# A change to a kernel

A Trainium2 kernel in raw Bass. Each change is traced through the code before it is run; then its result is given, and at the end why.

## The inputs

From the reference program:

~~~python
D_MODEL = 1024
BATCH = 1
SEQ = 1024
DEPTH = 2
CTX_LEN = 256
GRID_W = 64
D_MIX = D_MODEL
N_GROUPS = 4
GROUP_W = D_MIX // N_GROUPS
HEAD_DIM = 64
GROUP_HEADS = GROUP_W // HEAD_DIM
NORM_EPS = 1e-6
CONV_W = GROUP_W
MLA_HEADS = GROUP_HEADS
MLA_NOPE = HEAD_DIM
MLA_ROPE = HEAD_DIM // 2
MLA_QK = MLA_NOPE + MLA_ROPE
MLA_V = HEAD_DIM
MLA_W = MLA_HEADS * MLA_V
KV_RANK = D_MODEL // 8
ROPE_BASE = 10000.0
Q_BLOCK = 128
RWKV_HEADS = GROUP_HEADS
RWKV_N = HEAD_DIM
RWKV_W = GROUP_W
DECAY_LORA = 64
ICLR_LORA = 64
GATE_LORA = 128
RWKV_GN_EPS = 64e-5
RET_HEADS = GROUP_HEADS
RET_DK = HEAD_DIM
RET_DV = HEAD_DIM
RET_W = GROUP_W
RET_CHUNK = 128
RET_THETA_BASE = 10000.0
N_EXP = 16
CAP_FACTOR = 2
EXP_FF = D_MODEL
COLS_CONV = 3 * CONV_W
COLS_MLA = MLA_HEADS * MLA_QK + KV_RANK + MLA_ROPE
COLS_RWKV = 3 * RWKV_W + DECAY_LORA + ICLR_LORA + GATE_LORA
COLS_RET = 4 * RET_W
IN_COLS = COLS_CONV + COLS_MLA + COLS_RWKV + COLS_RET
~~~

The reference program's inputs, by name, type and shape:

~~~text
x: float32 [1, 1024, 1024]
c: float32 [1, 1024]
ctx: float32 [1, 256, 1024]
c_ctx: float32 [1024]
w_ada: float32 [2, 1024, 6144]
b_ada: float32 [2, 6144]
g_norm1: float32 [2, 1024]
g_norm2: float32 [2, 1024]
w_in: float32 [2, 1024, 3360]
w_out: float32 [2, 1024, 1024]
conv_w: float32 [2, 3, 256]
g_out_conv: float32 [2, 256]
g_kv_norm: float32 [2, 128]
w_uk: float32 [2, 128, 256]
w_uv: float32 [2, 128, 256]
g_q_norm: float32 [2, 96]
g_k_norm: float32 [2, 96]
g_out_mla: float32 [2, 256]
rwkv_mu: float32 [2, 1024]
rwkv_w0: float32 [2, 2, 256]
rwkv_w2: float32 [2, 2, 64, 256]
rwkv_a0: float32 [2, 2, 256]
rwkv_a2: float32 [2, 2, 64, 256]
rwkv_g2: float32 [2, 128, 256]
rwkv_k_k: float32 [2, 256]
rwkv_k_a: float32 [2, 256]
rwkv_r_k: float32 [2, 256]
g_ln_x: float32 [2, 256]
g_ret_norm: float32 [2, 256]
w_router: float32 [2, 1024, 16]
b_router: float32 [2, 16]
w_gate: float32 [2, 16, 1024, 1024]
w_up: float32 [2, 16, 1024, 1024]
w_down: float32 [2, 16, 1024, 1024]
~~~

## The kernel

This version passes the check below. Parts that the changes do not touch are left out, as marked.

~~~python
from contextlib import ExitStack
import numpy as np
import concourse.bass as bass
from concourse import mybir
ALU = mybir.AluOpType
ACT = mybir.ActivationFunctionType
F32 = mybir.dt.float32
I32 = mybir.dt.int32
U32 = mybir.dt.uint32
AX_X = mybir.AxisListType.X
P = 128
D = 1024
KT = D // P
CTX, SEQ = 256, 1024
T = CTX + SEQ
NT = T // P
NCT = CTX // P
# ... lines 18 to 20 left out
GW = 256
HD = 64
H = 4
QK = 96
C_MLA, C_RWKV, C_RET = 768, 1312, 2336
W_MLA, W_RET = 544, 1024
NE, FF = 16, 1024
CAPX, CAPC = 2 * SEQ // NE, 2 * CTX // NE
CH = 64
LEVELS = 6
DB = 16
TOP = (4, 5)
LWC = -float(np.exp(-0.5))
# ... lines 34 to 40 left out
    def up(self, n=1):
        self.made += n
        return self.sem, n
    def at(self, k):
        return self.sem, self.base + k
# ... lines 46 to 64 left out
def linker(eng, sig):
    def link(ins):
        ins.then_inc(*sig.up())
        eng.wait_ge(sig.sem, sig.made)
    return link
def constants():
    f = np.float32
    i = np.arange(P)
# ... lines 73 to 79 stand in the diff
        nlev[:, 0, s] = -((b % 2 == 1) & (a == b - 1)).astype(f)
        nlev[:, 1, s] = -((a % 2 == 1) & (b == a - 1)).astype(f)
    spread = np.zeros((P, DB, P), f)
    for n in range(DB):
        spread[:, n] = (i[:, None] % DB == n) & (i[:, None] // DB == i[None, :] // DB)
# ... lines 85 to 87 left out
    dmask = (i[:, None] % CH // DB == j[None, :] // DB).astype(f)
# ... lines 89 to 106 left out
    reset = np.ones((P, T), f)
# ... lines 108 to 123 left out
    out = dict(sel=np.tile(np.eye(32, dtype=f), (4, 1)), ident=np.eye(P, dtype=f), flip=np.ascontiguousarray(np.eye(P, dtype=f)[::-1]), ones=np.ones((P, P), f), blk=blk, masks=masks.reshape(P, -1),
               nlev=nlev.reshape(P, -1), spread=spread.reshape(P, -1), dsel=dsel, dmask=dmask, reset=reset, dmat=dmat.reshape(P, -1), xi=xi.reshape(P, -1),
               zeta=zeta.reshape(P, -1), gdec=gdec, rope_m=rm.reshape(SEQ, -1), rope_r=rr.reshape(SEQ, -1))
    return {k: np.ascontiguousarray(v.astype(f)) for k, v in out.items()}
class Bufs:
    def __init__(self, nc, ctx, stage):
        self.nc, self.ctx, self.stage = nc, ctx, stage
    def __call__(self, name, shape, dt=F32):
        return self.ctx.enter_context(self.nc.sbuf_tensor(f"{self.stage}_{name}", shape, dt))
# ... lines 133 to 138 left out
MOD_LOADS = KT
class ModRows:
    def __init__(self, nc, g, I, sb, blocks, bank, ring):
        self.nc, self.g, self.I, self.blocks, self.bank, self.ring = nc, g, I, blocks, bank, ring
# ... lines 143 to 146 left out
        sg = g.sg
        self.w_in, self.b_in = [sg(f"mod_in{i}") for i in range(ring)], [sg(f"mod_bias_in{b}") for b in range(len(blocks))]
        self.summed, self.used, self.ready, self.stored = sg("mod_mm"), sg("mod_used"), sg("mod_ready"), sg("stored")
    def load_bias(self, sp, b):
        l, c0 = self.blocks[b]
# ... lines 152 to 154 left out
    def load(self, sp, j):
        l, c0 = self.blocks[j // MOD_LOADS]
# ... lines 157 to 174 left out
    def store(self, sp, b):
        l, c0 = self.blocks[b]
        sp.wait_ge(*self.used.at(b + 1))
        for q in range(4):
            sp.dma_start(self.g.mod[l, :, c0 + 512 * q:c0 + 512 * q + 512], self.rows[32 * q:32 * q + 2, b]).then_inc(*self.stored.up(16))
# ... lines 180 to 184 left out
def stage_project(nc, g, I, l, M, need_ctx):
    sg, ps, hT, yT = g.sg, g.ps, g.hT, g.yT
# ... lines 187 to 197 left out
    for n, (c0, wd, kind, o) in enumerate(groups):
# ... lines 199 to 205 left out
    units = [x[1:] for x in items if x[0] == "unit"]
# ... lines 207 to 213 left out
    A_, B_, C_, D_ = range(4)
    P1, P2, P6, P5, P7, P4, P3 = range(1, 8)
    C11, C22, C21, C12 = range(1, 5)
    T1, T2, T3, T4 = range(1, 5)
    S1, S2, S3, S4 = range(1, 5)
    with ExitStack() as cx:
        sb = Bufs(nc, cx, f"p{l}")
        w = [first_weights(g), sb("w", [P, KT, 512])]
        S = sb("S", [P, 3, 4, SEQ // 2])
        TW = sb("T", [P, 4, 4, 256])
# ... lines 224 to 565 left out
    sg, ps, hT = g.sg, g.ps, g.hT
    QT, KTr, V = S["QT"], S["KT"], S["V"]
    w = mla_weights(g)
    HALF = W_MLA // 2
    LAT = slice(384, 512)
    with ExitStack() as cx:
        sb = Bufs(nc, cx, f"m{l}")
# ... lines 573 to 602 left out
        G = sb("G", [P, 2, KT])
# ... lines 604 to 727 left out
                def x_out(t):
                    act.wait_ge(*xtr.at(2 * t + 1))
                    if t == 0:
                        act.wait_ge(*xcd.at(n_coef))
                    s = 1 if t < NCT else 0
                    for k in range(4):
                        ins = nc.scalar.activation(hT[:, k, t * P:(t + 1) * P], ps[:, XB, k * P:(k + 1) * P],
                                                   ACT.Identity, bias=mc[:, s, 0, k:k + 1], scale=G[:, s, k:k + 1])
                    ins.then_inc(*xea.up())
# ... lines 737 to 829 left out
                def x_out(t):
                    dve.wait_ge(*xtr.at(2 * t + 2))
                    s = 1 if t < NCT else 0
                    for k in range(4, 8):
                        ins = nc.vector.tensor_scalar(hT[:, k, t * P:(t + 1) * P], ps[:, XB, (k - 4) * P:(k - 3) * P],
                                                      G[:, s, k:k + 1], mc[:, s, 0, k:k + 1], ALU.mult, ALU.add)
                    ins.then_inc(*xed.up())
# ... lines 837 to 977 left out
    sg, ps, yT = g.sg, g.ps, g.yT
# ... lines 979 to 981 left out
    units = [(t, h, NCT if t < NCT else NT) for t in qtiles for h in range(H)]
# ... lines 983 to 998 left out
        sb = Bufs(nc, cx, f"a{l}")
# ... lines 1000 to 1031 left out
                def turn(u, i):
                    n = place[u, i]
                    if i == 0:
                        pe.wait_ge(*ex.at(u + 1))
                    if n:
                        turned_out(pe, n - 1)
                    k0, nk = turn_groups(u)[i]
                    for k in range(nk):
                        ins = nc.tensor.transpose(ps[:, TB, k * P:(k + 1) * P], pr[:, u % NP, (k0 + k) * P:(k0 + k + 1) * P], g.ident)
                    ins.then_inc(*tg.up())
                def values(k):
                    turned_out(pe, place[2 * k + 1, len(turn_groups(2 * k + 1)) - 1])
                    if k:
                        pe.wait_ge(*ote.at(k))
                        pe.wait_ge(*od.at(k))
                    if k >= 3:
                        pe.wait_ge(*ye.at((k - 1) // 2))
                    nk = units[2 * k][2]
                    for kt in range(nk):
                        for h in range(2):
                            ins = nc.tensor.matmul(ps[HD * h:HD * h + HD, OB, 0:P], V[:, kt, units[2 * k + h][1]], pt[:, k % 2, h, kt],
                                                   start=(kt == 0), stop=(kt == nk - 1))
                    ins.then_inc(*pv.up())
# ... lines 1055 to 1142 left out
def stage_retention(nc, g, I, l, R_rwkv, need_ctx):
    sg, ps, yT = g.sg, g.ps, g.yT
    t_first = 0 if need_ctx else NCT
    with ExitStack() as cx:
        sb = Bufs(nc, cx, f"r{l}")
# ... lines 1148 to 1156 left out
        G = sb("G", [P, NT, GW])
# ... lines 1158 to 1173 left out
        with nc.Block() as block:
# ... lines 1175 to 1279 left out
            def _(pe):
# ... lines 1281 to 1288 left out
                def sums(t):
# ... lines 1290 to 1294 left out
                    for d in range(2):
                        for h in range(H):
                            hp, c = slice(HD * (h % 2), HD * (h % 2) + HD), h // 2 * P + HD * (h % 2)
# ... lines 1298 to 1306 left out
        sg.settle(stage_over=False)
# ... lines 1308 to 1313 left out
        with nc.Block() as block:
# ... lines 1315 to 1318 left out
            def _(pe):
                def scores(n):
                    ts = slice(tiles[n] * P, (tiles[n] + 1) * P)
                    if n >= 2:
                        pe.wait_ge(*ptd.at(n - 1))
                    for h in range(H):
                        hp = slice(HD * (h % 2), HD * (h % 2) + HD)
# ... lines 1326 to 1329 left out
                def outputs(n):
                    t, b = tiles[n], OB[n % 2]
                    ts = slice(t * P, (t + 1) * P)
# ... lines 1333 to 1343 left out
                def turned(n):
# ... lines 1345 to 1361 left out
            def _(dve):
# ... lines 1363 to 1375 left out
                def gated(n):
# ... lines 1377 to 1382 left out
                    nc.vector.tensor_tensor(on_, on_, G[:, tiles[n]], ALU.mult).then_inc(*od.up())
# ... lines 1384 to 1394 left out
            def _(pool):
                def state(n):
# ... lines 1397 to 1401 left out
                    nc.gpsimd.tensor_tensor(new, old, gd[:].unsqueeze(2).broadcast_to([P, 2, P]), ALU.mult).then_inc(*decayed.up())
# ... lines 1403 to 1414 left out
            def _(act):
                def put_out(n):
                    t = tiles[n]
                    act.wait_ge(*ytr.at(n + 1))
                    for i in range(2):
                        ins = nc.scalar.activation(yT[:, 6 + i, t * P:(t + 1) * P], ps[:, TB[n % 2], i * P:(i + 1) * P], ACT.Copy,
                                                   scale=gr[:, i:i + 1])
# ... lines 1422 to 1436 left out
def stage_rwkv_prep(nc, g, I, l, R, p):
    sg, ps, M = g.sg, g.ps, R["M"]
    A, G, E, KK, KS = *(R[n] for n in ("A", "G", "E", "KK")), R["KS"][p]
# ... lines 1440 to 1443 left out
    KR, BK, ET, tiny = R["KR"], R["BK"], R["ET"], R["tiny"]
    TD, dsel = R["TD"], R["dsel"]
# ... lines 1446 to 1448 left out
    bkd, dm, cd, rm, ru, rs = ([sg(f"rw_{n}{d}") for d in range(2)] for n in ("bkd", "dmm", "cmp", "spr", "rmul", "rsub"))
    def step(d, n):
        j = n if d == 0 else DB - 1 - n
        return j, slice(j + 1, DB) if d == 0 else slice(0, j)
    sqd, wm, am, ssm, acted, gxd, gd, exd, chain = (sg(n) for n in ("sq_done", "rw_wm", "rw_am", "rw_ssm", "evac_a", "rw_gx",
# ... lines 1454 to 1462 stand in the diff
            sp.dma_start(R["reset"][:], g.C["reset"]).then_inc(*small.up(16))
# ... lines 1464 to 1470 stand in the diff
            sp.wait_ge(*masks_in.at(64 if p == 0 else 16))
            sp.wait_ge(*small.at(32))
        @block.tensor
        def _(pe):
            def product(b, lhsT, rhs, spans):
# ... lines 1476 to 1493 stand in the diff
            cx, xx = SPANS[:1], SPANS[1:]
            product(0, *decay[0], cx)
            product(1, *decay[0], xx).then_inc(*wm.up())
# ... lines 1497 to 1507 left out
            product(0, g.blk, KK, cx).then_inc(*ssm.up())
            pe.wait_ge(*lnd.at(1))
            for d in range(2):
                pe.wait_ge(*bkd[d].at(1))
                for n in range(NB):
                    h, t = n % 2, n // 2
                    hp = slice(HD * h, HD * h + HD)
                    for c in range(4):
# ... lines 1516 to 1525 stand in the diff
                    if n == 0:
                        pe.wait_ge(*cd[d].at(1))
                    if n >= 2:
# ... lines 1529 to 1536 stand in the diff
                for (t0, tw, _), b in zip(allv, banks):
                    ins = nc.scalar.activation(dst[:, t0:t0 + tw], bank(ps, b, tw), ACT.Sigmoid, bias=bias)
                ins.then_inc(*acted.up())
            def affine(d, n):
                act.wait_ge(*acted.at(n))
                nc.scalar.activation(E[d][:], A[d][:], ACT.Identity, bias=R["oka"][:, p:p + 1], scale=R["ka"][:, p:p + 1]).then_inc(*kad.up())
            act.wait_ge(*wm.at(1))
            sigmoid(SG[0], (0, 1), R["w0"][:, 0, p:p + 1])
            nc.scalar.activation(KK[:], k, ACT.Square, scale=R["kk"][:, p:p + 1]).then_inc(*sqd.up())
# ... lines 1546 to 1558 left out
            nc.scalar.activation(KS[:], KS[:], ACT.Exp, scale=-0.5).then_inc(*g.rq.up())
            for d in range(2):
                act.wait_ge(*gxd.at(d + 1))
# ... lines 1562 to 1575 stand in the diff
            dve.wait_ge(*small.at(32))
            for d in range(2):
                nc.vector.tensor_copy(TD[:, d], dsel[:, 0:DB].unsqueeze(1).broadcast_to([P, NB, DB]))
            for d in range(2):
                dve.wait_ge(*acted.at(2 * d + 1))
                scan = nc.vector.tensor_tensor_scan(G[d][:], R["reset"][:], SG[d][:], 0.0, ALU.mult, ALU.add)
# ... lines 1582 to 1587 left out
                if d == 0:
                    nc.vector.tensor_tensor(GX[d][:], G[d][:], SG[d][:], ALU.subtract).then_inc(*gxd.up())
                else:
# ... lines 1591 to 1594 left out
                    nc.vector.tensor_tensor(G[d][:], GX[d][:], SG[d][:], ALU.add).then_inc(*gd.up())
            for d in range(2):
                dve.wait_ge(*kad.at(d + 1))
                nc.vector.tensor_tensor(E[d][:], E[d][:], k, ALU.mult).then_inc(*ed.up())
            dve.wait_ge(*g.rq.at(1))
            nc.vector.scalar_tensor_tensor(KK[:], k, R["kk"][:, p:p + 1], KS[:], ALU.mult, ALU.mult).then_inc(*kkd.up())
            dve.wait_ge(*kkd.at(1))
            dve.wait_ge(*ed.at(2))
            for d in range(2):
                nc.vector.tensor_tensor(A[d][:], A[d][:], KK[:], ALU.mult).then_inc(*akd.up())
# ... lines 1605 to 1613 stand in the diff
                for c, b in enumerate(DBANKS[d]):
                    a = slice(c * NT, c * NT + NT)
                    blocks = ps[:, b, 0:32 * NT].rearrange("p (b u n) -> p b u n", u=2, n=DB)
                    link(nc.vector.tensor_scalar(AD[:, d, a], blocks[:, :, 0], dsel[:, DB:DB + 1], None, ALU.mult))
                    ins = nc.vector.scalar_tensor_tensor(AD[:, d, a], blocks[:, :, 1], dsel[:, DB + 1:DB + 2], AD[:, d, a], ALU.mult, ALU.add)
# ... lines 1619 to 1621 left out
            for n in range(DB - 1):
                for d in range(2):
# ... lines 1624 to 1628 left out
                    nc.vector.tensor_tensor(TP[:, d, :, cols], ps[:, RING[d][n % 2], 0:NB * w].rearrange("p (b n) -> p b n", b=NB),
                                            TD[:, d, :, j:j + 1].broadcast_to([P, NB, w]), ALU.mult).then_inc(*ru[d].up())
                for d in range(2):
                    j, cols = step(d, n)
                    dve.wait_ge(*ru[d].at(n + 1))
# ... lines 1634 to 1639 stand in the diff
    sg.settle()
def stage_rwkv_scan(nc, g, I, l, R, p, need_ctx):
    sg, ps, M, yT = g.sg, g.ps, R["M"], g.yT
    KR, BK, ET, TD, BT = R["KR"], R["BK"], R["ET"], R["TD"], R["BYTOK"]
    order = [list(range(NT)), [1, 0] + list(range(NT - 1, NCT - 1, -1))]
    chunks = [[0, 1], [1, 0]]
    DD = (0, 1)
# ... lines 1647 to 1655 stand in the diff
        S = [sb(f"S{d}", [P, 3, CH]) for d in DD]
        LV, CA, YB = [0, 4], [2, 6], [3, 7]
# ... lines 1658 to 1664 stand in the diff
        def has_y(d, s):
            return need_ctx or order[d][s] >= NCT
        def n_y(d, s):
            return sum(has_y(d, u) for u in range(s))
# ... lines 1669 to 1677 stand in the diff
                def carry_r(d, s, q):
                    n, c = 2 * s + q, chunks[d][q]
                    if q == 0:
# ... lines 1681 to 1687 stand in the diff
                                               start=False, stop=True, skip_group_check=True)
                    ins.then_inc(*rm[d].up())
# ... lines 1690 to 1699 stand in the diff
                            pe.wait_ge(*ye[d].at(n_y(d, s)))
                        elif q == 1:
                            pe.wait_ge(*ym[d].at(2 * n_y(d, s) + 1))
                        for h in range(2):
                            nc.tensor.matmul(ps[HALF[h], YB[d], HALF[c]], S[d][HALF[h], n % 3], KE[d][HALF[h], s % 2, 1, HALF[c]],
                                             start=True, stop=False, skip_group_check=True)
                def carry_s(d, s, q):
                    n, c = 2 * s + q, chunks[d][q]
                    pe.wait_ge(*ue[d].at(n + 1))
                    for h in range(2):
                        ins = nc.tensor.matmul(ps[HALF[h], CA[d], Pc], keys(d, s, c, h), values(d, s, c, h), start=True, stop=True)
# ... lines 1711 to 1723 stand in the diff
                        for h in range(2):
# ... lines 1725 to 1738 stand in the diff
                    pe.wait_ge(*xe[d].at(s * NLV + v + 1))
# ... lines 1740 to 1786 stand in the diff
                    n, c = 2 * s + q, chunks[d][q]
                    k = 2 * order[d][s] + c
                    dve.wait_ge(*smm[d].at(n + 1))
                    nc.vector.scalar_tensor_tensor(S[d][:, (n + 1) % 3], S[d][:, n % 3], ET[d][:, 1, k:k + 1], ps[:, CA[d], Pc],
                                                   ALU.mult, ALU.add).then_inc(*su[d].up())
                def y_out(d, s):
                    if has_y(d, s):
# ... lines 1794 to 1796 left out
                        o = ps[:, YB[d], 0:P]
                        if s < order[1 - d].index(t):
                            nc.vector.tensor_copy(y, o).then_inc(*ye[d].up())
# ... lines 1800 to 1829 stand in the diff
                            carry_s(d, s - 1, 0)
                    for d in DD:
# ... lines 1832 to 1841 stand in the diff
            @block.gpsimd
# ... lines 1843 to 1861 stand in the diff
                            pool.wait_ge(*smm[d].at(2 * (s - 1)))
                        for a in range(2):
                            ins = nc.gpsimd.tensor_tensor(KE[d][:, s % 2, a].rearrange("p (c n) -> p c n", c=2),
                                                          KR[d][:, a, t * P:(t + 1) * P].rearrange("p (c n) -> p c n", c=2),
# ... lines 1866 to 1870 left out
            def _(act):
                def r_out(d, s, q):
                    n = 2 * s + q
                    act.wait_ge(*rm[d].at(n + 1))
                    nc.scalar.activation(RR[d][:], ps[:, CA[d], Rc], ACT.Copy, scale=-1.0).then_inc(*re[d].up())
                def u_out(d, s, q):
                    n, c = 2 * s + q, chunks[d][q]
                    act.wait_ge(*umm[d].at(n + 1))
# ... lines 1879 to 1881 left out
                def x_out(d, s, v):
                    act.wait_ge(*xm[d].at(s * NLV + v + 1))
                    nc.scalar.copy(X[d][:].rearrange("p u n -> p (u n)"), ps[:, LV[d], 0:P]).then_inc(*xe[d].up())
                for s in range(NT + 1):
                    inv, car = s < NT, s > 0
# ... lines 1887 to 1892 left out
                    for d in DD:
                        if inv:
                            x_out(d, s, 0)
                    for d in DD:
# ... lines 1897 to 1906 stand in the diff
    sp.dma_start(g.M[:, k, 0:D], I["w_out"][l, k * P:(k + 1) * P]).then_inc(*done.up(16))
# ... lines 1908 to 1914 stand in the diff
    with ExitStack() as cx:
        sb = Bufs(nc, cx, f"ro{l}")
        br = sb("br", [P, 2, P])
# ... lines 1918 to 1920 left out
        with nc.Block() as block:
# ... lines 1922 to 1948 left out
            def _(act):
                for p in range(2):
                    act.wait_ge(*ycd.at(p + 1))
                    nc.scalar.activation(SQ[p][:, al], YC[p][:, al], ACT.Square).then_inc(*sqd.up())
# ... lines 1953 to 1958 left out
                for p in range(2):
                    act.wait_ge(*lnd.at(p + 1))
                    nc.scalar.activation(RS[p][:, al], RS[p][:, al], ACT.Exp, scale=-0.5).then_inc(*g.rq.up())
# ... lines 1962 to 1990 left out
def affinity_rows(g, t):
    p0, c0 = (64, t) if t < NCT else (32 * ((t - NCT) // 4), (t - NCT) % 4)
    return g.aff[p0:p0 + NE, c0 * P:(c0 + 1) * P]
def stage_out(nc, g, I, l, need_ctx):
    sg, ps, yT, M = g.sg, g.ps, g.yT, g.M
    pairs = [(t, t + 1) for t in range(0 if need_ctx else NCT, NT, 2)]
    N = len(pairs)
    order = [t for a, b in pairs for t in (b, a)]
    A_, B_, C_, D_ = 0, 1, 2, 3
# ... lines 2000 to 2002 left out
    with ExitStack() as cx:
        sb = Bufs(nc, cx, f"o{l}")
# ... lines 2005 to 2008 left out
        br = sb("br", [P, NE])
# ... lines 2010 to 2022 left out
        T1, T2, T4 = (ws[:, i] for i in range(3))
# ... lines 2024 to 2044 left out
        lm, lte, sm, lgd, exd, afd, at, ae = sg("ro_lm"), sg("ro_lte"), sg("ro_sm"), sg("ro_lg"), sg("ro_ex"), sg("ro_aff"), sg("ro_at"), sg("ro_ae")
# ... lines 2046 to 2050 left out
        with nc.Block() as block:
            @block.sync
            def _(sp):
                for m in range(2):
                    sp.dma_start(xi_[:, m], g.x_rows(I, l, order[m])).then_inc(*x_in[m].up(16))
# ... lines 2056 to 2343 left out
    src = I[{"g": "w_gate", "u": "w_up", "d": "w_down"}[name[0]]][l, e].rearrange("(k p) f -> p k f", p=P)
# ... lines 2345 to 2348 left out
def stage_topk(nc, g, I, l, need_ctx):
    sg, ps = g.sg, g.ps
    HALF = SEQ // 2
    NP = 64 + NE if need_ctx else 32 + NE
    A, B, C = slice(0, NE), slice(32, 32 + NE), slice(64, 64 + NE)
    t0 = float(CTX if need_ctx else 0)
    with ExitStack() as cx:
        sb = Bufs(nc, cx, f"k{l}")
# ... lines 2357 to 2420 left out
def stage_moe(nc, g, I, l, need_ctx):
    sg, ps = g.sg, g.ps
    RW, w = MOE_RW, g.moe_w
    A_, B_, C_, D_, CB, CD, YB = 0, 1, 2, 3, 4, 5, 6
# ... lines 2425 to 2428 left out
    with ExitStack() as cx:
        sb = Bufs(nc, cx, f"e{l}")
# ... lines 2431 to 2470 left out
        with nc.Block() as block:
# ... lines 2472 to 2722 left out
            def _(dve):
# ... lines 2724 to 2743 left out
                def weight_sums(e, i):
# ... lines 2745 to 2748 left out
                    for q, m in enumerate("gu"):
# ... lines 2750 to 2760 left out
                        to, a, b = ((b11, b12, b11), (t2[:, q], b22, b11), (b12, b22, b12), (b21, t2[:, q], b21))[i]
                        nc.vector.tensor_tensor(to, a, b, ALU.subtract).then_inc(*td.up())
# ... lines 2763 to 2784 left out
                for e in range(NE):
# ... lines 2786 to 2798 left out
                    nc.vector.scalar_tensor_tensor(ye[:], bank(ps, YB, D), g.gate[:, 0, e:e + 1], rows[:], ALU.mult, ALU.mult).then_inc(*yd.up())
# ... lines 2800 to 2814 left out
def build(nc, I, C, out, dbg=None):
# ... lines 2816 to 2818 left out
    def dram(name, shape):
        if dbg is not None and name in dbg:
            return nc.dram_tensor("out_dbg_" + name, shape, F32, kind="ExternalOutput").ap()
        return nc.dram_tensor(name, shape, F32, kind=kind).ap()
# ... lines 2823 to 2826 left out
    g.C, g.out = C, out
# ... lines 2828 to 2835 left out
    with ExitStack() as ctx:
        g.sg = Signals(ctx, nc)
        fixed = Bufs(nc, ctx, "all")
        g.ps = ctx.enter_context(nc.psum_tensor("ps", [P, 8, 512], F32))
        tabs = fixed("tabs", [P, 3, P])
        g.ident, g.ones, g.blk = tabs[:, 0], tabs[:, 1], tabs[:, 2]
# ... lines 2842 to 2852 left out
        with nc.Block() as block:
# ... lines 2854 to 2858 left out
            def _(sp):
                for n, name in enumerate(("ident", "ones", "blk")):
                    sp.dma_start(tabs[:, n], C[name]).then_inc(*small.up(16))
                sp.dma_start(g.sel[:], C["sel"]).then_inc(*small.up(16))
                sp.wait_ge(*small.at(64))
        g.sg.settle()
        for l in range(DEPTH):
            need_ctx = l < DEPTH - 1
            with ExitStack() as lay:
                g.yT = lay.enter_context(nc.sbuf_tensor(f"yT{l}", [P, KT, T], F32))
                M = g.M = lay.enter_context(nc.sbuf_tensor(f"M{l}", [P, 8, T], F32))
                with ExitStack() as mix:
                    with ExitStack() as norm:
# ... lines 2872 to 2877 left out
                        stage_project(nc, g, I, l, M, need_ctx)
                    sb = Bufs(nc, mix, f"rw{l}")
                    R = dict(M=M, w0=sb("w0", [P, 2, 2]), a0=sb("a0", [P, 2, 2]), wa2=sb("wa2", [P, 2, GW]),
                             kk=sb("kk", [P, 2]), ka=sb("ka", [P, 2]), oka=sb("oka", [P, 2]), rk=sb("rk", [P, 2]), gln=sb("gln", [P, 2]),
# ... lines 2882 to 2896 stand in the diff
                                R["dsel"] = ob("dsel", [P, DB + 2])
                                R.update((n, ob(n, [P, 2, T])) for n in ("SG", "GX"))
# ... lines 2899 to 2902 left out
            with nc.sbuf_tensor(f"moe_w{l}", [P, MOE_RW, 4, 512], F32) as g.moe_w:
# ... lines 2904 to 2908 left out
def kernel(**inputs):
# ... lines 2910 to 2914 left out
    arrays, I, C = {}, {}, {}
# ... lines 2916 to 2918 left out
        I[name] = nc.dram_tensor(f"in_{name}_dram", a.shape, _mybir.dt.from_np(a.dtype), kind="ExternalInput").ap()
    for name, a in constants().items():
        arrays[f"const_{name}_dram"] = a
        C[name] = nc.dram_tensor(f"const_{name}_dram", a.shape, _mybir.dt.from_np(a.dtype), kind="ExternalInput").ap()
# ... lines 2923 to 2926 left out
~~~

## The check

Each version is built for the chip and then run in the instruction-level simulator with its race detector on. The run must end, and the outputs must be finite and agree with the reference within bounds. A version can fail by a data race, a semaphore race, a deadlock, NaN or inf, wrong values, a read of memory that it has not written, or a refusal by the build. The simulator fills memory that was never written with NaN and refuses most reads of bytes that still belong to an earlier tile. The race detector takes semaphore waits and drains, with what follows from them, as order. Queue order serves between TensorE's matmuls and transposes, except in the row-tile case below; on another engine it does not order a compute instruction's write after an earlier compute instruction's read, whatever the distance. It also counts as data races, when nothing orders them, two engines on one PSUM bank and 32-partition quadrant, reads included; two matmuls from different row tiles of one tiling mode into one bank and quadrant; and two Pool instructions in which different Q7 cores both read or both write the same 16 partitions, the cores being counted from each operand's start partition. A wait on an engine's compute instruction covers its earlier compute instructions. Most reads of SBUF or PSUM bytes last written under another tensor's name are refused, padding included.

## Change 1, to the kernel above

~~~diff
--- before.py
+++ after.py
@@ -73,7 +73,7 @@
     j = np.arange(CH)
     strict, incl = i[:, None] % CH < j[None, :], i[:, None] % CH <= j[None, :]
     after, from_ = i[:, None] % CH > j[None, :], i[:, None] % CH >= j[None, :]
-    masks = np.stack([np.stack([strict, strict, incl, incl], 1), np.stack([after, after, from_, from_], 1)], 1).astype(f)
+    masks = np.stack([np.stack([strict, incl, incl], 1), np.stack([after, from_, from_], 1)], 1).astype(f)
     nlev = np.zeros((P, 2, len(TOP), CH), f)
     for s, v in enumerate(TOP):
         a, b = i[:, None] % CH // (1 << v), j[None, :] // (1 << v)
@@ -1454,9 +1454,12 @@
                                                                     "rw_g", "rw_ex", "dve_chain"))
     ed, kkd, kad, akd, masks_in = sg("rw_e"), sg("rw_kk"), sg("rw_ka"), sg("rw_ak"), sg("rw_masks_in")
     allv, lnd, small = views(True), sg("ln_done"), sg("small_in")
-    turned, tok_out, ksd = sg("transposed"), sg("rw_tok"), sg("rw_ks")
-    BT, TBANKS = R["BYTOK"], (6, 3, 7, 4)
-    units = [(d, t) for t in range(NT) for d in range(2)]
+    turned, tok_all, tok_out, ksd = sg("transposed"), sg("rw_tok_all"), sg("rw_tok"), sg("rw_ks")
+    padded = sg("rw_padded")
+    BT, TBANKS = R["BYTOK"], ((3, 6), (4, 7))
+    HALF = [slice(0, CH), slice(CH, P)]
+    def chunked(a):
+        return a[:].rearrange("p (c n) -> p c n", n=CH)
     with nc.Block() as block:
         @block.sync
         def _(sp):
@@ -1464,7 +1467,7 @@
             sp.dma_start(dsel[:], g.C["dsel"]).then_inc(*small.up(16))
             if p == 0:
                 sp.dma_start(R["dmask"][:], g.C["dmask"]).then_inc(*masks_in.up(16))
-                sp.dma_start(R["masks"][:], g.C["masks"].rearrange("p (d a n) -> p d a n", d=2, a=4)).then_inc(*masks_in.up(16))
+                sp.dma_start(R["masks"][:], g.C["masks"].rearrange("p (d a n) -> p d a n", d=2, a=3)).then_inc(*masks_in.up(16))
                 sp.dma_start(R["nlev"][:], g.C["nlev"].rearrange("p (d a n) -> p d a n", d=2, a=len(TOP))).then_inc(*masks_in.up(16))
             sp.wait_ge(*gd.at(2))
             sp.dma_start(spread, g.C["spread"].rearrange("p (j n) -> p j n", j=DB)).then_inc(*masks_in.up(16))
@@ -1476,18 +1479,21 @@
                 for s, (t0, tw) in enumerate(spans):
                     ins = nc.tensor.matmul(ps[:, b + s, 0:tw], lhsT, rhs[:, t0:t0 + tw], start=True, stop=True)
                 return ins
-            def by_token(u):
-                d, t = units[u]
-                if u >= 4:
-                    pe.wait_ge(*tok_out.at(u - 3))
-                b = TBANKS[u % 4]
+            def by_token(t):
+                if t >= 2:
+                    pe.wait_ge(*tok_out.at(t - 1))
+                b = TBANKS[t % 2]
+                def turn(h, to, src, at):
+                    return nc.tensor.transpose(ps[:, b[h], to * CH:to * CH + CH], src[HALF[h], at * CH:at * CH + P], g.ident[HALF[h], HALF[h]])
+                for d in range(2):
+                    for c in range(2):
+                        turn(0, 3 * d + 1 + c, R["BKp"][d], 4 * t + 2 * c + 2)
+                        turn(1, 3 * d + 1 + c, R["BKp"][d], 4 * t + 2 * c + 1)
                 for c in range(2):
-                    own = slice(t * P + CH * c, t * P + CH * c + CH)
-                    for src, r, slot in ((BK[d][:, 0], 1, c), (BK[d][:, 1], 0, c), (M[:, 4 + p], 0, 2 + c)):
-                        for h in range(2):
-                            r0, c0 = CH * (1 - h if r else h), slot * P + CH * h
-                            ins = nc.tensor.matmul(ps[r0:r0 + CH, b, c0:c0 + CH], src[:, own], g.ident[:, CH * h:CH * h + CH], start=True, stop=True)
-                ins.then_inc(*turned.up())
+                    turn(0, 6 + c, M[:, 4 + p:7 + p].rearrange("p a n -> p (a n)"), 2 * t + c)
+                    turn(1, 6 + c, M[:, 3 + p:6 + p].rearrange("p a n -> p (a n)"), 2 * NT + 2 * t + c - 1)
+                turn(0, 0, R["BKp"][0], 4 * t)
+                turn(0, 3, R["BKp"][1], 4 * t).then_inc(*turned.up())
             pp = slice(p * P, (p + 1) * P)
             decay = [(R["wa2"][0:64, d, pp], M[0:64, 6]) for d in range(2)]
             rate = [(R["wa2"][64:128, d, pp], M[64:128, 6]) for d in range(2)]
@@ -1516,10 +1522,11 @@
                         cs = slice(t * P + 32 * c, t * P + 32 * c + 32)
                         r0 = CH * (1 - h) + 32 * (c % 2)
                         ins = nc.tensor.matmul(ps[r0:r0 + 32, DBANKS[d][c // 2], 32 * t:32 * t + 32],
-                                               BK[d][hp, 0, cs], KR[d][hp, 0, cs], start=True, stop=True)
+                                               BK[d][hp, 2 * t + c // 2, 0, 32 * (c % 2):32 * (c % 2) + 32], KR[d][hp, 0, cs], start=True, stop=True)
                 ins.then_inc(*dm[d].up())
             pe.wait_ge(*masks_in.at(64 if p == 0 else 16))
             pe.wait_ge(*acted.at(4))
+            pe.wait_ge(*padded.at(1))
             for n in range(DB - 1):
                 for d in range(2):
                     j, cols = step(d, n)
@@ -1529,8 +1536,8 @@
                         pe.wait_ge(*ru[d].at(n - 1))
                     nc.tensor.matmul(ps[:, RING[d][n % 2], 0:NB * (cols.stop - cols.start)].rearrange("p (b n) -> p b n", b=NB), spread[:, j],
                                      AD[:, d, :, cols], start=True, stop=True).then_inc(*rm[d].up())
-                for u in range(len(units) * n // (DB - 1), len(units) * (n + 1) // (DB - 1)):
-                    by_token(u)
+                for t in range(NT * n // (DB - 1), NT * (n + 1) // (DB - 1)):
+                    by_token(t)
         @block.scalar
         def _(act):
             def sigmoid(dst, banks, bias):
@@ -1562,14 +1569,22 @@
                 nc.scalar.activation(KR[d][:, 0], GX[d][:], ACT.Exp, scale=LWC).then_inc(*exd.up())
                 act.wait_ge(*gd.at(d + 1))
                 nc.scalar.activation(KR[d][:, 1], G[d][:], ACT.Exp, scale=LWC).then_inc(*exd.up())
-                nc.scalar.activation(BK[d][:, 0], G[d][:], ACT.Exp, scale=-LWC).then_inc(*exd.up())
+                nc.scalar.activation(BK[d][:, :, 0], chunked(G[d]), ACT.Exp, scale=-LWC).then_inc(*exd.up())
                 NC = T // CH
                 for a, b, w in (((1, 0, NC - 1), (0, 0, 1)) if d == 0 else ((0, 1, NC - 1), (NC - 1, 0, 1))):
                     nc.scalar.activation(ET[d][:, 1, a:a + w], ET[d][:, 0, b:b + w], ACT.Exp, scale=LWC)
             act.wait_ge(*ksd.at(1))
-            for u, (d, t) in enumerate(units):
-                act.wait_ge(*turned.at(u + 1))
-                nc.scalar.copy(BT[d][:, t].rearrange("p a n -> p (a n)"), ps[:, TBANKS[u % 4]]).then_inc(*tok_out.up())
+            both = R["wide"][:].rearrange("p a n -> p (a n)").rearrange("p (d t b n) -> p d t b n", d=2, t=NT, b=4)
+            for t in range(NT):
+                act.wait_ge(*turned.at(t + 1))
+                b = TBANKS[t % 2]
+                two = ps[:, b[0]:b[1] + 1:b[1] - b[0]]
+                rows_ = two[:, :, 0:6 * CH].rearrange("p h (d n) -> p h d n", d=2)
+                to = both[:, :, t].rearrange("p d b n -> p b d n")
+                nc.scalar.copy(to[:, 2:4], two[:, :, 6 * CH:8 * CH].unsqueeze(2).broadcast_to([P, 2, 2, P])).then_inc(*tok_all.up())
+                nc.scalar.copy(to[:, 0:2], rows_[:, :, :, CH:3 * CH]).then_inc(*tok_all.up())
+                act.wait_ge(*tok_all.at(2 * t + 2))
+                nc.scalar.copy(to[CH:P, 0], rows_[CH:P, 0, :, 0:2 * CH]).then_inc(*tok_out.up())
         @block.vector
         def _(dve):
             link = linker(dve, chain)
@@ -1605,9 +1620,9 @@
                 dve.wait_ge(*exd.at(3 * d + 3))
                 nc.vector.tensor_tensor(KR[d][:, 0], KR[d][:, 0], KK[:], ALU.mult)
                 nc.vector.tensor_tensor(KR[d][:, 1], KR[d][:, 1], r, ALU.mult)
-                link(nc.vector.tensor_tensor(BK[d][:, 1], E[d][:], BK[d][:, 0], ALU.mult))
+                link(nc.vector.tensor_tensor(BK[d][:, :, 1], chunked(E[d]), BK[d][:, :, 0], ALU.mult))
                 dve.wait_ge(*akd.at(d + 1))
-                nc.vector.tensor_tensor(BK[d][:, 0], BK[d][:, 0], A[d][:], ALU.mult).then_inc(*bkd[d].up())
+                nc.vector.tensor_tensor(BK[d][:, :, 0], BK[d][:, :, 0], chunked(A[d]), ALU.mult).then_inc(*bkd[d].up())
             dve.wait_ge(*masks_in.at(64 if p == 0 else 16))
             for d in range(2):
                 dve.wait_ge(*dm[d].at(1))
@@ -1634,6 +1649,10 @@
                     nc.vector.tensor_tensor(TD[:, d, :, cols], TD[:, d, :, cols], TP[:, d, :, cols], ALU.subtract).then_inc(*rs[d].up())
         @block.gpsimd
         def _(pool):
+            for d in range(2):
+                for e in (0, 2 * T + CH):
+                    ins = nc.gpsimd.memset(R["BKp"][d][:, e:e + CH], 0.0)
+            ins.then_inc(*padded.up())
             pool.wait_ge(*ed.at(2))
             pool.wait_ge(*bkd[1].at(1))
             nc.gpsimd.tensor_tensor(KS[:], E[0][:], E[1][:], ALU.add).then_inc(*ksd.up())
@@ -1647,9 +1666,9 @@
     HALF = [slice(0, CH), slice(CH, P)]
     with ExitStack() as cx:
         sb = Bufs(nc, cx, f"s{l}{p}")
-        UM = [sb(f"UM{d}", [P, 2, 2, 4, CH]) for d in DD]
+        UM = [sb(f"UM{d}", [P, 2, 2, 3, CH]) for d in DD]
         NL = [sb(f"NL{d}", [P, len(TOP), 2, CH]) for d in DD]
-        TS = [sb(f"TS{d}", [P, 2, 2, 2, CH]) for d in DD]
+        TS = [sb(f"TS{d}", [P, 3, 2, 2, CH]) for d in DD]
         X = [sb(f"X{d}", [P, 2, CH]) for d in DD]
         KE = [sb(f"KE{d}", [P, 2, 2, P]) for d in DD]
         RR = [sb(f"RR{d}", [P, CH]) for d in DD]
@@ -1658,7 +1677,7 @@
         Rc, Uc, Pc = slice(0, CH), slice(CH, 2 * CH), slice(2 * CH, 3 * CH)
         def sig(name):
             return [sg(f"rw_{name}{d}") for d in DD]
-        p0, p1, um, nl, ts, tx = sig("p0"), sig("p1"), sig("um"), sig("nl"), sig("ts"), sig("tx")
+        p0, p1, um, br, nl, ts, tx = sig("p0"), sig("p1"), sig("um"), sig("br"), sig("nl"), sig("ts"), sig("tx")
         xm, xe, tm, kd, rm, re = sig("xm"), sig("xe"), sig("tm"), sig("ke"), sig("rmm"), sig("re")
         umm, ue, smm, su, ym, ye = sig("umm"), sig("ue"), sig("smm"), sig("su"), sig("ym"), sig("ye")
         NLV = len(TOP)
@@ -1669,9 +1688,9 @@
         def toks(d, s, c):
             return slice(order[d][s] * P + CH * c, order[d][s] * P + CH * c + CH)
         def keys(d, s, c, h):
-            return BT[d][:, order[d][s], c, HALF[h]]
+            return BT[d][:, order[d][s], h, HALF[c]]
         def values(d, s, c, h):
-            return BT[d][:, order[d][s], 2 + c, HALF[h]]
+            return BT[d][:, order[d][s], 2 + h, HALF[c]]
         with nc.Block() as block:
             @block.tensor
             def _(pe):
@@ -1681,7 +1700,7 @@
                         pe.wait_ge(*kd[d].at(s + 1))
                     pe.wait_ge(*su[d].at(n + 1))
                     for h in range(2):
-                        nc.tensor.matmul(ps[HALF[1 - h], CA[d], Rc], UM[d][HALF[h], s % 2, c, 1], values(d, s, c, h)[HALF[h]],
+                        nc.tensor.matmul(ps[HALF[1 - h], CA[d], Rc], UM[d][HALF[h], s % 2, c, 0], values(d, s, c, h)[HALF[h]],
                                          start=True, stop=False, skip_group_check=True)
                     for h in range(2):
                         ins = nc.tensor.matmul(ps[HALF[1 - h], CA[d], Rc], KE[d][HALF[h], s % 2, 0, HALF[c]], S[d][HALF[h], n % 3],
@@ -1690,10 +1709,10 @@
                 def carry_u(d, s, q):
                     n, c = 2 * s + q, chunks[d][q]
                     if q == 0:
-                        pe.wait_ge(*ts[d].at((s + 1) * (NLV + 1)))
+                        pe.wait_ge(*ts[d].at((s + 1) * NLV))
                     pe.wait_ge(*re[d].at(n + 1))
                     for h in range(2):
-                        ins = nc.tensor.matmul(ps[HALF[1 - h], CA[d], Uc], TS[d][HALF[1 - h], s % 2, 1, c], RR[d][HALF[1 - h]], start=True, stop=True)
+                        ins = nc.tensor.matmul(ps[HALF[1 - h], CA[d], Uc], TS[d][HALF[1 - h], s % 3, 1, c], RR[d][HALF[1 - h]], start=True, stop=True)
                     ins.then_inc(*umm[d].up())
                     if has_y(d, s):
                         if q == 0 and n_y(d, s):
@@ -1711,13 +1730,13 @@
                     ins.then_inc(*smm[d].up())
                     if has_y(d, s):
                         for h in range(2):
-                            ins = nc.tensor.matmul(ps[HALF[h], YB[d], HALF[c]], values(d, s, c, h), UM[d][:, s % 2, c, 2 + h],
+                            ins = nc.tensor.matmul(ps[HALF[h], YB[d], HALF[c]], values(d, s, c, h), UM[d][:, s % 2, c, 1 + h],
                                                    start=False, stop=True, skip_group_check=True)
                         ins.then_inc(*ym[d].up())
                 def products(s, first):
                     for d in DD:
                         if first and s:
-                            pe.wait_ge(*ts[d].at(s * (NLV + 1)))
+                            pe.wait_ge(*ts[d].at(s * NLV))
                         elif not first:
                             pe.wait_ge(*p0[d].at(4 * s + 4))
                     for c in range(2):
@@ -1725,14 +1744,18 @@
                             for d in DD:
                                 a = d if first else 1 - d
                                 out = ps[HALF[h if a else 1 - h], LV[d] + c, 0:4 * CH].rearrange("p (b n) -> p b n", n=CH)[:, a:3 + h:2 + h - a]
-                                nc.tensor.matmul(out, BK[d][HALF[h], a, toks(d, s, c)], KR[d][HALF[h], :, toks(d, s, c)], start=True, stop=True) \
+                                nc.tensor.matmul(out, BK[d][HALF[h], 2 * order[d][s] + c, a], KR[d][HALF[h], :, toks(d, s, c)], start=True, stop=True) \
                                     .then_inc(*(p0 if first else p1)[d].up())
                 def level_x(d, s, v):
-                    pe.wait_ge(*nl[d].at(s * NLV + v + 1))
-                    pe.wait_ge(*ts[d].at(s * (NLV + 1) + v + 1))
+                    if v == 0:
+                        pe.wait_ge(*br[d].at(s + 1))
+                        pe.wait_ge(*nl[d].at(s + 1))
+                        pe.wait_ge(*um[d].at(s + 1))
+                    else:
+                        pe.wait_ge(*ts[d].at(s * NLV + v))
                     for c in range(2):
                         for h in range(2):
-                            ins = nc.tensor.matmul(ps[HALF[h], LV[d], c * CH:(c + 1) * CH], NL[d][HALF[h], v, c], TS[d][HALF[h], s % 2, 0, c],
+                            ins = nc.tensor.matmul(ps[HALF[h], LV[d], c * CH:(c + 1) * CH], NL[d][HALF[h], v, c], TS[d][HALF[h], s % 3, 0, c],
                                                    start=True, stop=True)
                     ins.then_inc(*xm[d].up())
                 def level_t(d, s, v):
@@ -1740,47 +1763,45 @@
                     for a in range(0 if v < NLV - 1 else 1, 2):
                         for c in range(2):
                             for h in range(2):
-                                T1 = TS[d][HALF[h], s % 2, 1, c]
+                                T1 = TS[d][HALF[h], s % 3, 1, c]
                                 left, right = ((T1, X[d][HALF[h], c]), (X[d][HALF[h], c], T1))[a]
                                 ins = nc.tensor.matmul(ps[HALF[h], LV[d] + 1, (2 * a + c) * CH:(2 * a + c + 1) * CH], left, right,
                                                        start=True, stop=True)
                     ins.then_inc(*tm[d].up())
                 for s in range(NT + 1):
                     inv, car = s < NT, s > 0
-                    if inv:
-                        products(s, True)
                     for d in DD:
                         if car:
                             carry_r(d, s - 1, 0)
                     if inv:
+                        products(s, True)
                         products(s, False)
                     for d in DD:
                         if car:
                             carry_u(d, s - 1, 0)
                     for d in DD:
+                        if inv:
+                            level_x(d, s, 0)
+                    for d in DD:
                         if car:
                             carry_s(d, s - 1, 0)
                     for d in DD:
                         if inv:
-                            level_x(d, s, 0)
+                            level_t(d, s, 0)
                     for d in DD:
                         if car:
                             carry_r(d, s - 1, 1)
                     for d in DD:
                         if inv:
-                            level_t(d, s, 0)
-                    for d in DD:
+                            level_x(d, s, 1)
                         if car:
                             carry_u(d, s - 1, 1)
                     for d in DD:
                         if inv:
-                            level_x(d, s, 1)
+                            level_t(d, s, 1)
                     for d in DD:
                         if car:
                             carry_s(d, s - 1, 1)
-                    for d in DD:
-                        if inv:
-                            level_t(d, s, 1)
             @block.vector
             def _(dve):
                 def carry_s(d, s, q):
@@ -1800,30 +1821,37 @@
                         else:
                             dve.wait_ge(ye[1 - d].sem, ye[1 - d].made)
                             nc.vector.tensor_tensor(y, y, o, ALU.add).then_inc(*ye[d].up())
+                def level_rows(d, s):
+                    dve.wait_ge(*(p0 if d == 0 else p1)[d].at(4 * s + 4))
+                    nc.vector.tensor_tensor(NL[d][:], ps[:, LV[d]:LV[d] + 2, 0:CH].unsqueeze(1).broadcast_to([P, NLV, 2, CH]),
+                                            R["nlev"][:, d].unsqueeze(2).broadcast_to([P, NLV, 2, CH]), ALU.mult).then_inc(*nl[d].up())
                 def masked(d, s):
-                    dve.wait_ge(*p1[d].at(4 * s + 4))
-                    nc.vector.tensor_tensor(UM[d][:, s % 2].rearrange("p h a n -> p h (a n)"), ps[:, LV[d]:LV[d] + 2, 0:4 * CH],
-                                            R["masks"][:, d].rearrange("p a n -> p (a n)").unsqueeze(1).broadcast_to([P, 2, 4 * CH]),
+                    dve.wait_ge(*(p1 if d == 0 else p0)[d].at(4 * s + 4))
+                    nc.vector.tensor_tensor(UM[d][:, s % 2].rearrange("p c a n -> p c (a n)"), ps[:, LV[d]:LV[d] + 2, CH:4 * CH],
+                                            R["masks"][:, d].rearrange("p a n -> p (a n)").unsqueeze(1).broadcast_to([P, 2, 3 * CH]),
                                             ALU.mult).then_inc(*um[d].up())
                 def block_rows(d, s):
                     dve.wait_ge(*tx[d].at(s + 1))
-                    T_ = TS[d][:, s % 2]
-                    nc.vector.transpose(T_[:, 0].rearrange("p u n -> p (u n)"), T_[:, 1].rearrange("p u n -> p (u n)")).then_inc(*ts[d].up())
+                    T_ = TS[d][:, s % 3]
+                    nc.vector.transpose(T_[:, 0].rearrange("p u n -> p (u n)"), T_[:, 1].rearrange("p u n -> p (u n)")).then_inc(*br[d].up())
                 def level_t(d, s, v):
                     dve.wait_ge(*tm[d].at(s * NLV + v + 1))
-                    dve.wait_ge(*ts[d].at(s * (NLV + 1) + v + 1))
+                    if v == 0:
+                        dve.wait_ge(*br[d].at(s + 1))
+                    else:
+                        dve.wait_ge(*ts[d].at(s * NLV + v))
                     a = 0 if v < NLV - 1 else 1
-                    T2 = TS[d][:, s % 2, a:2].rearrange("p a u n -> p (a u n)")
+                    T2 = TS[d][:, s % 3, a:2].rearrange("p a u n -> p (a u n)")
                     nc.vector.tensor_tensor(T2, T2, ps[:, LV[d] + 1, 2 * CH * a:4 * CH], ALU.add).then_inc(*ts[d].up())
                 for d in DD:
                     nc.vector.memset(S[d][:], 0.0).then_inc(*su[d].up())
+                for d in DD:
+                    block_rows(d, 0)
                 for s in range(NT + 1):
                     inv, car = s < NT, s > 0
                     for d in DD:
                         if inv:
-                            block_rows(d, s)
-                    for d in DD:
-                        if inv:
+                            level_rows(d, s)
                             masked(d, s)
                     for d in DD:
                         if car:
@@ -1832,10 +1860,14 @@
                         if inv:
                             level_t(d, s, 0)
                     for d in DD:
+                        if s + 1 < NT:
+                            block_rows(d, s + 1)
+                    for d in DD:
+                        if inv:
+                            level_t(d, s, 1)
+                    for d in DD:
                         if car:
                             carry_s(d, s - 1, 1)
-                        if inv:
-                            level_t(d, s, 1)
                     for d in DD:
                         if car:
                             y_out(d, s - 1)
@@ -1843,19 +1875,14 @@
             def _(pool):
                 for s in range(NT):
                     for d in DD:
-                        if s >= 2:
-                            pool.wait_ge(*umm[d].at(2 * (s - 1)))
+                        if s >= 3:
+                            pool.wait_ge(*umm[d].at(2 * (s - 2)))
                         t = order[d][s]
                         for c in range(2):
-                            ins = nc.gpsimd.tensor_tensor(TS[d][:, s % 2, 1, c].rearrange("p (b n) -> p b n", n=DB),
+                            ins = nc.gpsimd.tensor_tensor(TS[d][:, s % 3, 1, c].rearrange("p (b n) -> p b n", n=DB),
                                                           TD[:, d, c * NT + t].unsqueeze(1).broadcast_to([P, CH // DB, DB]),
                                                           R["dmask"][:].rearrange("p (b n) -> p b n", n=DB), ALU.mult)
                         ins.then_inc(*tx[d].up())
-                    for v in range(NLV):
-                        for d in DD:
-                            pool.wait_ge(*um[d].at(s + 1))
-                            nc.gpsimd.tensor_tensor(NL[d][:, v], UM[d][:, s % 2, :, 0],
-                                                    R["nlev"][:, d, v].unsqueeze(1).broadcast_to([P, 2, CH]), ALU.mult).then_inc(*nl[d].up())
                     for d in DD:
                         t = order[d][s]
                         if s >= 2:
@@ -1897,10 +1924,10 @@
                         if car:
                             r_out(d, s - 1, 1)
                     for d in DD:
+                        if inv:
+                            x_out(d, s, 1)
                         if car:
                             u_out(d, s - 1, 1)
-                        if inv:
-                            x_out(d, s, 1)
         sg.settle()
 W_EARLY, W_LATE = (0, 1, 2, 3, 6), (4, 5, 7)
 def load_w_out(sp, g, I, l, k, done):
@@ -1908,7 +1935,8 @@
 def stage_rwkv_out(nc, g, I, l, R, need_ctx):
     sg, ps, M = g.sg, g.ps, R["M"]
     y, v = [g.yT[:, 4 + p] for p in range(2)], [M[:, 4 + p] for p in range(2)]
-    YC, SQ, RS = ([R[n][p][:, a] for p in range(2)] for n, a in (("KR", 0), ("KR", 1), ("BK", 0)))
+    YC, SQ = ([R["KR"][p][:, a] for p in range(2)] for a in range(2))
+    RS = [R["BKp"][p][:, 0:T] for p in range(2)]
     vw = views(need_ctx)
     spans = [(s, t0, tw) for s, (t0, tw) in enumerate(SPANS) if need_ctx or s > 0]
     al = slice(vw[0][0], T)
@@ -2882,15 +2910,16 @@
                              g2=sb("g2", [P, GW]),
                              tiny=sb("tiny", [P, 1]))
                     stage_retention(nc, g, I, l, R, need_ctx)
-                    R.update(masks=sb("masks", [P, 2, 4, CH]), nlev=sb("nlev", [P, 2, len(TOP), CH]), dmask=sb("dmask", [P, CH]), TD=sb("TD", [P, 2, 2 * NT, DB]), KR=[sb(f"KR{d}", [P, 2, T]) for d in range(2)], BK=[sb(f"BK{d}", [P, 2, T]) for d in range(2)],
+                    R.update(masks=sb("masks", [P, 2, 3, CH]), nlev=sb("nlev", [P, 2, len(TOP), CH]), dmask=sb("dmask", [P, CH]), TD=sb("TD", [P, 2, 2 * NT, DB]), KR=[sb(f"KR{d}", [P, 2, T]) for d in range(2)], BKp=[sb(f"BK{d}", [P, 2 * T + 2 * CH]) for d in range(2)],
                              ET=[sb(f"ET{d}", [P, 2, T // CH]) for d in range(2)], KS=[sb(f"KS{p}", [P, T]) for p in range(2)])
+                    R["BK"] = [b[:, CH:CH + 2 * T].rearrange("p (c a n) -> p c a n", a=2, n=CH) for b in R["BKp"]]
                     for p in range(2):
                         with ExitStack() as pr:
                             tb = Bufs(nc, pr, f"rp{l}{p}")
                             wide = tb("wide", [P, 8, T])
-                            R["G"], R["reset"], R["KK"] = [wide[:, 0], wide[:, 1]], wide[:, 2], wide[:, 4]
+                            R["wide"], R["G"], R["reset"], R["KK"] = wide, [wide[:, 0], wide[:, 1]], wide[:, 2], wide[:, 4]
                             R["A"], R["E"] = [wide[:, 3], wide[:, 5]], [wide[:, 6], wide[:, 7]]
-                            R["BYTOK"] = [wide[:, 4 * d:4 * d + 4].rearrange("p a n -> p (a n)").rearrange("p (t a n) -> p t a n", t=NT, a=4)
+                            R["BYTOK"] = [wide[:, 4 * d:4 * d + 4].rearrange("p a n -> p (a n)").rearrange("p (t b n) -> p t b n", t=NT, b=4)
                                           for d in range(2)]
                             with ExitStack() as one:
                                 ob = Bufs(nc, one, f"ro{l}{p}")
~~~

### Trace

1. Hunks in order.
 - `masks` loses one strict plane: 3 per direction.
 - Prep header: `TBANKS` becomes bank pairs (3,6),(4,7); new signals `tok_all`, `padded`; helper `chunked`.
 - The masks DMA takes a=3.
 - `by_token(t)`: 64-row transposes into two banks, one per head half.
 - `dm` matmul: BK re-indexed by chunk.
 - PE waits `padded`; the loop issues NT tiles rather than 20 units.
 - ACT: BK exp through the chunked view; three copies per tile into `wide`.
 - DVE: BK products in chunked form.
 - Pool: memsets of the BKp pads.
 - Scan: UM 4 to 3 planes, TS 2 to 3 slots, new `br`, `keys`/`values` re-indexed, `ts` counts NLV per step.
 - PE: products, levels and carries reordered.
 - DVE: new `level_rows` builds NL from PSUM; `masked` takes columns CH:4CH; `block_rows` runs one step ahead.
 - Pool: NL work removed, TS wait moved. ACT: order of `x_out(1)` and `u_out(1)`.
 - `stage_rwkv_out`: RS moves to BKp. Allocations follow.

2. Do the transposes put data where `keys` expects it? BKp has 42 blocks of 64 columns: pads 0 and 41, and chunk m's pair at 1+2m (b) and 2+2m (k). The removed code put k on rows HALF[h] and b on rows HALF[1-h]. Head 1 reads from block 4t+2c+1, giving b on rows 0-63 and k on rows 64-127, as needed. Head 0 reads from 4t+2c+2, giving k on rows 0-63 and the next chunk's b above. Slots 0 and 3 start at block 4t, so slot 3d has chunk 2t's b in its upper rows and slot 3d+1 has chunk 2t+1's. `to[CH:P, 0]` taken from `rows_[CH:P, 0, :, 0:2 * CH]` repairs that half. At t=9 the last block read is 41, a zeroed pad; at t=0 it is block 0, likewise.

3. Are the V reads in range? Head 0, t=9, c=1 reads blocks 19 and 20, the latter being the start of M[:,5+p]. For p=1 that is M[0:64,6], which the decay matmul already reads. Head 1, t=0, c=0 reads block 19, the tail of M[:,3+p], then the V chunk. The spilled rows sit in the half of `values` that does not hold V. `u_out`'s destination is in lines left out.

4. Do the transposes collide? Row tile 0 writes bank b[0] and row tile 64 writes b[1], always different banks. For t>=2, `tok_out.at(t - 1)` means tile t-2, the last user of the pair, is evacuated. The tile loop is empty at n=0, issues t=0 at n=1, t=1 at n=2 and t=9 at n=14. Banks 3 and 4,7 are first used at the same n as in the removed schedule, and 6 one later.

5. ACT copies: `ps[:, 3:7:3]` is banks 3 and 6; `4:8:3` is 4 and 7. Shapes are [P,2,2,128] on both sides. The overlapping third copy waits `tok_all.at(2 * t + 2)`, so write after write is ordered. Overwriting `wide` follows `ksd`, which follows `bkd[1]`, which follows `exd` and the G reads. The pads are memset before `padded`, which PE awaits. These close.

6. Space: UM shrinks 1024 B per direction and TS grows 1024 B, net zero; masks fall 512 B, BKp grows 2 x 512 B. Net growth is 512 B. The full total cannot be formed from the printed lines.

7. Scan product layout. `a = d if first else 1 - d`, and the output slice `a:3+h:2+h-a` gives a=0 blocks 0 and 2+h on rows HALF[1-h], and a=1 blocks 1 and 2+h on rows HALF[h]. Block 0 is the only one NL needs. For d=0 the first phase (`p0`) writes block 0; for d=1 the second phase (`p1`) does. UM's new index 0 is old block 1, and 1+h is old 2+h, matching `carry_r` and `carry_s`.

8. Is `level_rows` ordered against all PE accesses of its banks? DVE runs `dve.wait_ge(*(p0 if d == 0 else p1)[d].at(4 * s + 4))`, then reads `ps[:, LV[d]:LV[d] + 2, 0:CH]` on all 128 partitions. With s=0, d=0 it waits p0[0] >= 4 and reads banks 0 and 1. On PE, `products(0, False)` waits only p0[0] >= 4 and p0[1] >= 4, then writes `ps[HALF[h], LV[0] + c, ...]` with a=1: blocks 1 and 2+h of those same banks 0 and 1, over both partition halves. PE's waits on `nl` and `um` come only later, in `level_x(d, s, 0)`. So the DVE read and PE's four d=0 second-phase matmuls are both released by the first phase, and neither waits on the other.

9. Do the disjoint columns save it? The read covers columns 0:64 and the writes start at 64. The Trainium skill's PSUM page says TensorE writes and VectorE reads in one bank and 32-partition quadrant collide even on disjoint columns, so a guard must go by bank and quadrant. The check counts that as a data race. The removed `masked` waited p1 in both directions before any read, and the removed Pool code took NL from UM in SBUF; the earlier wait and the PSUM read are both new.

10. Could a DVE delay order it? `block_rows(d, 0)` waits `tx` from Pool, which only delays DVE and adds no edge from the second phase to the read. At s=5 the same holds with p0[0] >= 24; at s=9 with 40. For d=1 the wait is on p1[1], after which PE does not touch LV[1] until `level_x` has `nl` and `um`. That direction is sound, as is `masked(0)`, which waits p1[0].

11. Any deadlock or earlier trouble in the scan? `ts` counts two per step, so PE's `ts.at(s * NLV)` is met by the previous step's `level_t`. `block_rows(s+1)` needs Pool's TS of s+1, which from slot 3 on waits `umm` of s-2, issued in PE iteration s-1. ACT's `x_out(1)`, `u_out(1)` per direction matches PE's `level_x(1)`, `carry_u(1)`. No cycle. The new `tensor_tensor` has one PSUM input and matching [P,2,2,64] shapes. Prep and its settle come before the scan and showed no fault.

12. Weighing: the layout algebra, pads and slot reuse hold up; unseen lines and the unformed space total leave a small doubt. The d=0 `level_rows` read beside PE's second-phase writes in banks LV[0] and LV[0]+1 is unordered on every schedule, from s=0 of the first scan. The forecast is a data race on a PSUM bank.

Verdict before the run: it fails with a data race (chance of passing: 5 in 100).

### Result

The version failed with a data race.

~~~text
PsumBankConflict: PSUM bank conflict (core 0): PE WRITE(ps) and the earlier DVE READ(ps) both use PSUM bank 0, partitions 0-31, and nothing orders them: the earlier instruction is DVE instruction #777 and engine PE is only synchronized with DVE instructions through #772.
Prior Instruction I-8225 : DVE TensorTensor wait:S[signal10]>=15 out=[dt.float32@s00_NL0_set:[[256, 128], [1, 256]]] in=[dt.float32@ps_set:[[4096, 128], [0, 2], [512, 2], [1, 64]], dt.float32@rw0_nlev_set:[[256, 128], [64, 2], [0, 2], [1, 64]]] op=AluOpType.mult  update:S[signal18]++1
Current Instruction I-6830 :  PE Matmult wait:S[signal11]>=15 out=[dt.float32@ps_set+64:[[4096, 64], [1, 128]]] in=[dt.float32@rw0_KR0_set:[[2560, 64], [1280, 2], [1, 64]], dt.float32@rw0_BK0_set+128:[[2688, 64], [1, 64]]] start_tensor_calc=True stop_tensor_calc=True tile_size=(64, 64) tile_position=(0, 0)  update:S[signal12]++1
~~~

## Trying a fix

Step 8 found it: the DVE TensorTensor into NL0 (signal10>=15, `p0[0]`) reads bank 0, and the PE Matmult at ps+64 (signal11>=15, `p0[1]`) writes it unordered. `level_rows` must wait for `p1[0]`, the last such write; `masked(1)` follows a `p1[1]` wait.

~~~diff
--- before.py
+++ after.py
@@ -1823,5 +1823,5 @@
                             nc.vector.tensor_tensor(y, y, o, ALU.add).then_inc(*ye[d].up())
                 def level_rows(d, s):
-                    dve.wait_ge(*(p0 if d == 0 else p1)[d].at(4 * s + 4))
+                    dve.wait_ge(*p1[d].at(4 * s + 4))
                     nc.vector.tensor_tensor(NL[d][:], ps[:, LV[d]:LV[d] + 2, 0:CH].unsqueeze(1).broadcast_to([P, NLV, 2, CH]),
                                             R["nlev"][:, d].unsqueeze(2).broadcast_to([P, NLV, 2, CH]), ALU.mult).then_inc(*nl[d].up())
~~~

With `p1[d]` at 4 * s + 4, every product into banks LV[d] and LV[d]+1 has ended before `level_rows` reads them, and PE returns there only after `nl` and `um`. No cycle arises: the second phase waits only `p0`. Counts and space stay as they were. The remaining risk is a fault later in the scan, in the second head pair or in left-out lines, such as the M reads beside weight loads. Chance of passing: 85 in 100.

The patched version passed the check.

The run confirms the missing order as the fault; the patched version was not run on a chip. The patch cures it and keeps the NL read from PSUM. It gives up the overlap of the d=0 read with its second-phase products. Another place to mend would be PE: a wait on `nl[0]` before those products keeps the early read but holds PE until that read has ended (not run).

## Why change 1 failed

The PSUM page's rule, which the check follows, is bank and 32-partition quadrant, so disjoint columns do not help. Before the change `masked` waited on `p1`, and Pool built NL from UM in SBUF, away from these banks. A chip can be hit too: the page reports `PSUM_COLLISION` and wrong reads when the accesses overlap (not run).

The trace in hindsight. The forecast was right, by the right cause; steps 8 and 9 decided it.

One false step: step 5, "Shapes are [P,2,2,128] on both sides", holds for the first two copies; the third, from `rows_[CH:P, 0, :, 0:2 * CH]`, is [64,2,128] on both sides. Its verdict is untouched.

Steps 3 and 6 left `u_out` and the space total to lines left out. The build reached the simulator, so space held; the patched version's pass bears out the transposed layout, the bank pairs of step 4 and the TS slot reuse for the simulator.

To carry over. When a change lets an engine touch PSUM at an earlier point, check it against every access by another engine to the same bank and quadrant, whatever the columns: one of the two must wait for the other. Here a read released by the first of two matmul phases was not ordered with the second.
